# A change to a kernel

A Trainium2 kernel in raw Bass. Each change is traced through the code before it is run; then its result is given, and at the end why.

## The inputs

From the reference program:

~~~python
D_MODEL = 1024
BATCH = 1
SEQ = 2048
DEPTH = 1
M_HEADS = 4
M_DH = D_MODEL // 8
M_W = M_HEADS * M_DH
M_CHUNK = 64
CONV_K = 4
F_HEADS = 8
F_DH = D_MODEL // 16
F_W = F_HEADS * F_DH
Q_BLOCK = 128
D_MIX = M_W + F_W
EPS = 1e-6
SPLITS = (M_W, M_W, M_W, M_W, M_W, M_HEADS, M_HEADS,
          F_W, F_W, F_W, F_W, F_HEADS)
SPLIT_IDX = [int(s) for s in np.cumsum(SPLITS)[:-1]]
D_IN = int(sum(SPLITS))
kernel_name = "hymba_mlstm_fox_adaln_layer"
_drawn_inputs = setup_inputs
def setup_inputs(seed: int = 0) -> dict:
    key = jax.random.key(seed)
    ks = jax.random.split(key, 16)
    f32 = jnp.float32
    x = jax.random.normal(ks[0], (BATCH, SEQ, D_MODEL), f32)
    c = jax.random.normal(ks[1], (BATCH, D_MODEL), f32)
    norm_g = 1.0 + 0.02 * jax.random.normal(ks[2], (DEPTH, D_MODEL), f32)
    w_ada = 0.5 * D_MODEL ** -0.5 * jax.random.normal(ks[3], (DEPTH, D_MODEL, 3 * D_MODEL), f32)
    b_ada = 0.02 * jax.random.normal(ks[4], (DEPTH, 3 * D_MODEL), f32)
    w_in = D_MODEL ** -0.5 * jax.random.normal(ks[5], (DEPTH, D_MODEL, D_IN), f32)
    conv_w = CONV_K ** -0.5 * jax.random.normal(ks[6], (DEPTH, CONV_K, 2 * M_W), f32)
    conv_b = 0.01 * jax.random.normal(ks[7], (DEPTH, 2 * M_W), f32)
    b_igate = 0.1 * jax.random.normal(ks[8], (DEPTH, M_HEADS), f32)
    b_fgate_m = (jnp.linspace(3.0, 6.0, M_HEADS, dtype=f32)[None, :]
                 + 0.1 * jax.random.normal(ks[9], (DEPTH, M_HEADS), f32))
    mlstm_norm_g = 1.0 + 0.02 * jax.random.normal(ks[10], (DEPTH, M_W), f32)
    b_fgate_f = (jnp.linspace(1.0, 5.0, F_HEADS, dtype=f32)[None, :]
                 + 0.1 * jax.random.normal(ks[11], (DEPTH, F_HEADS), f32))
    fox_qnorm_g = 1.0 + 0.02 * jax.random.normal(ks[12], (DEPTH, F_DH), f32)
    fox_knorm_g = 1.0 + 0.02 * jax.random.normal(ks[13], (DEPTH, F_DH), f32)
    w_out = D_MIX ** -0.5 * jax.random.normal(ks[14], (DEPTH, D_MIX, D_MODEL), f32)
    return {"x": x, "c": c, "norm_g": norm_g, "w_ada": w_ada, "b_ada": b_ada,
            "w_in": w_in, "conv_w": conv_w, "conv_b": conv_b, "b_igate": b_igate,
            "b_fgate_m": b_fgate_m, "mlstm_norm_g": mlstm_norm_g, "b_fgate_f": b_fgate_f,
            "fox_qnorm_g": fox_qnorm_g, "fox_knorm_g": fox_knorm_g, "w_out": w_out}
def setup_inputs(seed=0):
    import zlib
    import numpy as np
    out = dict(_drawn_inputs(seed))
    spreads = {}
    factors = {'norm_g': 6.396,
     'b_ada': 2.937,
     'conv_b': 64.0,
     'b_igate': 64.0,
     'mlstm_norm_g': 29.023,
     'fox_qnorm_g': 8.0,
     'fox_knorm_g': 8.0}
    for name, (base, spread) in spreads.items():
        noise = np.random.default_rng([zlib.crc32(name.encode()), seed]).standard_normal(out[name].shape)
        drawn = base * np.exp(spread * noise) if base else spread * noise
        out[name] = __import__('jax').numpy.asarray(drawn.astype(out[name].dtype))
    for name, factor in factors.items():
        out[name] = (out[name] * factor).astype(out[name].dtype)
    return out
~~~

## The kernel

This version passes the check below. Parts that the changes do not touch are left out, as marked.

~~~python
import math
from contextlib import ExitStack
import concourse.bass as bass
from concourse import mybir
F32 = mybir.dt.float32
F32R = mybir.dt.float32r
ALU = mybir.AluOpType
ACT = mybir.ActivationFunctionType
AX_X = mybir.AxisListType.X
P = 128
D_MODEL = 1024
SEQ = 2048
EPS = 1e-6
KT = D_MODEL // P
TT = SEQ // P
NB = 512
TB = SEQ // NB
M_HEADS, M_DH = 4, 128
F_HEADS, F_DH = 8, 64
M_W, F_W = M_HEADS * M_DH, F_HEADS * F_DH
CONV_K = 4
M_GATES = 5 * M_W
F_Q = M_GATES + 2 * M_HEADS
F_GATES = F_Q + 4 * F_W
D_IN = F_GATES + F_HEADS
M_TILES = 5 * M_W // P
F_TILES = 4 * F_W // P
U_TILES = M_TILES + F_TILES
HEADS_IN_TILE = P // F_DH
PARAM_ROWS = (CONV_K + 1) * 2 * M_HEADS + 2 + M_HEADS
CHUNK = 128
CHUNKS = SEQ // CHUNK
A_FV, A_MV, A_MO, A_MQ, A_MK, A_MZ, A_FZ = (i * M_HEADS for i in range(7))
COL_G, COL_WS, COL_EM, GATE_COLS = 0, 32, 64, 64 + M_HEADS
NORM_GAIN = (CONV_K + 1) * 2 * M_HEADS + 2
EXP_MAX = 88.0
MASKED = -1e30
ROW_I, ROW_F, ROW_FF = 0, 32, 64
def modulate_and_project(nc, a, scratch, keep):
    with ExitStack() as ctx:
        def sb(name, shape, dt=F32):
            return ctx.enter_context(nc.sbuf_tensor("a_" + name, shape, dt))
        def sem(name):
# ... lines 44 to 259 stand in the diff
            u_psum = sem("u_psum")
            half_free = sem("half_free")
            param_psum = sem("param_psum")
            gain_ready = sem("gain_ready")
            u_copied = sem("u_copied")
            squared = sem("squared")
# ... lines 266 to 268 left out
            mean_ready = sem("mean_ready")
            inverse_ready = sem("inverse_ready")
            root_ready = sem("root_ready")
            stage_hi = sem("stage_hi")
            sigmoid_ready = sem("sigmoid_ready")
            conv_started = sem("conv_started")
# ... lines 275 to 283 stand in the diff
            assert END == U_TILES and G % 2 == 0
# ... lines 285 to 317 stand in the diff
                    pool.wait_ge(finished, j + 4)
                    pool.dma_start(out, sb_view).then_inc(stored, 16)
                with pool.Fori(0, (TURN - NORM)) as n:
                    store(scratch["qkT"][:, bass.ds(n * P, P), :].rearrange("s p c -> p s c"), n + NORM, stage[:, :, :])
                with pool.Fori(0, END - TURN) as n:
                    store(scratch["arrays"][bass.ds(n * P, P), :], n + TURN, stage[:, 0, :])
# ... lines 324 to 339 stand in the diff
                    part = wg_land[:, :, first:first + count]
                    hi = wg_hi[:, :, row:row + count]
# ... lines 342 to 349 stand in the diff
                dve.tensor_copy(stage[0:ROW_FF + F_HEADS, 0, :],
                                ps_u[0:ROW_FF + F_HEADS, 1].rearrange("p b n -> p (b n)")).then_inc(half_free, 1)
                dve.wait_ge(half_free, 2)
                dve.sem_inc(finished, 1)
                def begin(par, n, j, split=True):
                    dve.wait_ge(u_psum, j + 2)
                    if split:
                        split_w(par, n + 1, j + 2)
# ... lines 358 to 360 left out
                with dve.Fori(0, (TURN - NORM) // 2) as n:
                    for par in range(2):
# ... lines 363 to 365 left out
                        dve.tensor_scalar(inv_rms[:, :], ps_u[:, par, 0, 0:TT * HEADS_IN_TILE], EPS, None,
                                          ALU.add).then_inc(mean_ready, 1)
                        dve.wait_ge(mean_ready, j + 1)
                        dve.reciprocal(inv_rms[:, :], inv_rms[:, :]).then_inc(inverse_ready, 1)
# ... lines 370 to 374 left out
                        dve.scalar_tensor_tensor(out=u_copy[:, par, :], in0=u_copy[:, par, :],
                                                 scalar=qk_gain[:, bass.ds(j, 1)], in1=flat(par),
                                                 op0=ALU.mult, op1=ALU.mult).then_inc(half_free, 1)
# ... lines 378 to 383 left out
                with dve.Fori(0, (CONV - TURN) // 2) as n:
                    for par in range(2):
# ... lines 386 to 391 left out
                        dve.sem_inc(half_free, 1)
                for kind, factor in ((0, 1.0), (1, float(M_DH) ** -0.5)):
                    with dve.Fori(0, G // 2) as n:
                        for par in range(2):
# ... lines 396 to 399 left out
                            for s in range(1, CONV_K):
                                dve.scalar_tensor_tensor(
                                    out=work[:, s:], in0=u_copy[:, par, 0:SEQ - s],
                                    scalar=params[:, bass.ds(i + (CONV_K - 1 - s) * 2 * G, 1)],
                                    in1=work[:, s:], op0=ALU.mult, op1=ALU.add).then_inc(tap_done, 1)
                                dve.wait_ge(tap_done, i * (CONV_K - 1) + s)
                                if s == 1:
                                    dve.sem_inc(half_free, 1)
                            dve.wait_ge(sigmoid_ready, i + 1)
                            dve.wait_ge(stored, (j + 1) * 16)
                            dve.scalar_tensor_tensor(out=stage[:, 0, :], in0=work[:, :], scalar=factor,
                                                     in1=stage[:, 1, :], op0=ALU.mult, op1=ALU.mult).then_inc(finished, 1)
                def silu(par, n, j, split):
# ... lines 413 to 417 left out
                    dve.sem_inc(half_free, 1)
                with dve.Fori(0, (END - SILU) // 2 - 1) as n:
# ... lines 420 to 423 left out
            @block.tensor
            def _(pe):
                def project(par, j, hi, lo, post=()):
                    for k in range(KT):
                        for b in range(TB):
                            cols = slice(b * NB, (b + 1) * NB)
                            pe.matmul(ps_u[:, par, b, :], hi[:, k, :], h_hi[:, k, cols], start=(k == 0), stop=False)
                            pe.matmul(ps_u[:, par, b, :], hi[:, k, :], h_lo[:, k, cols], start=False, stop=False)
                        for b in range(TB):
                            cols = slice(b * NB, (b + 1) * NB)
                            ins = pe.matmul(ps_u[:, par, b, :], lo[:, k, :], h_hi[:, k, cols],
                                            start=False, stop=(k == KT - 1))
                        for at, step in post:
                            if k == at:
# ... lines 438 to 444 stand in the diff
                    pe.wait_ge(squared, j + 1)
                    for t in range(TT):
                        ins = pe.matmul(ps_u[:, par, 0, t * HEADS_IN_TILE:(t + 1) * HEADS_IN_TILE],
                                        work[:, t * P:(t + 1) * P], head_mean[:, :], start=True, stop=True)
                    ins.then_inc(means_psum, 1)
                def turn(par, source):
                    view = ps_u[:, par].rearrange("p b (t n) -> p (b t) n", n=P)
                    for t in range(TT):
                        ins = pe.transpose(view[:, t, :], source[:, t * P:(t + 1) * P], ident[:, :])
                    ins.then_inc(post_psum, 1)
                def turned_norms(par, j):
                    pe.wait_ge(spread, j + 1)
                    turn(par, work)
# ... lines 458 to 465 stand in the diff
                project(1, 0, wg_hi[:, :, :], wg_lo[:, :, :])
                tile(0, 0)
                with pe.Fori(0, (TURN - NORM) // 2) as n:
                    tile(1, n * 2 + 1, ((2, head_means), (5, turned_norms)))
                    tile(0, n * 2 + 2, ((2, head_means), (5, turned_norms)))
                with pe.Fori(0, (CONV - TURN) // 2) as n:
                    tile(1, n * 2 + 1 + TURN, ((2, turned),))
                    tile(0, n * 2 + 2 + TURN, ((2, turned),))
                with pe.Fori(0, (END - CONV) // 2 - 1) as n:
# ... lines 475 to 477 left out
            @block.scalar
            def _(act):
                def copy(par, j, func=ACT.Copy):
# ... lines 481 to 487 left out
                act.activation(qk_gain[:, 0:G], params[:, 40:41].broadcast_to([P, G]), ACT.Copy,
                               scale=float(F_DH) ** -0.5)
                act.activation(qk_gain[:, G:2 * G], params[:, 41:42].broadcast_to([P, G]), ACT.Copy).then_inc(gain_ready, 1)
                with act.Fori(0, (TURN - NORM) // 2) as n:
                    for par in range(2):
# ... lines 493 to 497 left out
                        act.activation(inv_rms[:, :], inv_rms[:, :], ACT.Sqrt).then_inc(root_ready, 1)
# ... lines 499 to 502 left out
                with act.Fori(0, G // 2) as n:
                    for par in range(2):
                        copy(par, n * 2 + par + TURN + 2 * G, ACT.Sigmoid).then_inc(u_copied, 1)
                with act.Fori(0, G) as n:
                    for par in range(2):
# ... lines 508 to 510 left out
                        act.activation(work[:, :], flat(par), ACT.Identity,
                                       bias=params[:, bass.ds(i + CONV_K * 2 * G, 1)],
                                       scale=params[:, bass.ds(i + (CONV_K - 1) * 2 * G, 1)]).then_inc(conv_started, 1)
# ... lines 514 to 521 left out
def gate_rows(nc, a, scratch, keep):
    with ExitStack() as ctx:
        def sb(name, shape, dt=F32):
            return ctx.enter_context(nc.sbuf_tensor("g_" + name, shape, dt))
        def sem(name):
            return ctx.enter_context(nc.semaphore("g_" + name))
        R = ROW_FF + F_HEADS
        I, F, FF = slice(ROW_I, ROW_I + M_HEADS), slice(ROW_F, ROW_F + M_HEADS), slice(ROW_FF, ROW_FF + F_HEADS)
        LOGS = slice(0, R)
        pre = sb("pre", [R, SEQ])
        bias = sb("bias", [R, 1])
# ... lines 533 to 543 left out
        ident = sb("ident", [P, P])
        ps = ctx.enter_context(nc.psum_tensor("g_ps", [P, CHUNKS, P], F32))
        landed = sem("landed")
        zeroed = sem("zeroed")
        ident_ready = sem("ident_ready")
# ... lines 549 to 555 left out
        block = ctx.enter_context(nc.Block())
        @block.sync
        def _(sp):
            sp.dma_start(pre[:, :], scratch["gate_rows"]).then_inc(landed, 16)
            sp.wait_ge(step["bias_zero"], 1)
            for rows, name in ((I, "b_igate"), (F, "b_fgate_m"), (FF, "b_fgate_f")):
                sp.dma_start(bias[rows, :], a[name].rearrange("b h -> h b")).then_inc(landed, 16)
            sp.wait_ge(step["neg_sum_ready"], 1)
            sp.dma_start(scratch["f_negF"], neg_sum[FF, :]).then_inc(step["stored"], 16)
            sp.wait_ge(step["g_max_ready"], 1)
            sp.dma_start(scratch["m_G"], g_max[:, :]).then_inc(step["stored"], 16)
            sp.wait_ge(step["m_prev_ready"], 1)
            sp.dma_start(scratch["m_prev"], m_prev[:, :]).then_inc(step["stored"], 16)
            sp.wait_ge(step["exponentials"], 3)
            sp.dma_start(scratch["m_decay"], decay[:, :]).then_inc(step["stored"], 16)
            sp.wait_ge(step["stored"], 4 * 16)
        @block.gpsimd
        def _(pool):
            pool.memset(ident[:, :], 0.0).then_inc(zeroed, 1)
            pool.wait_ge(zeroed, 1)
            pool.affine_select(out=ident[:, :], in_=ident[:, :], compare_op=ALU.not_equal, fill=1.0, base=0,
                               pattern=[[-1, P]], channel_multiplier=1).then_inc(ident_ready, 1)
            pool.memset(columns[:, :], 0.0).then_inc(zeroed, 1)
            pool.memset(carried[:, :], 0.0).then_inc(zeroed, 1)
            pool.memset(keep_on[:, :], 1.0).then_inc(zeroed, 1)
            pool.wait_ge(zeroed, 4)
            pool.memset(chunked(keep_on[F, :])[:, :, 0:1], 0.0).then_inc(reset_ready, 1)
        @block.scalar
        def _(act):
            act.preload_act_table_set("natural_log_exp_and_others")
            act.wait_ge(step["biased"], 1)
            act.activation(log_f[LOGS, :], pre[LOGS, :], ACT.Abs).then_inc(step["magnitude"], 1)
            act.wait_ge(step["magnitude"], 1)
            act.activation(log_f[LOGS, :], log_f[LOGS, :], ACT.Exp, scale=-1.0).then_inc(step["exp_neg"], 1)
            act.wait_ge(step["exp_neg"], 1)
            act.activation(log_f[LOGS, :], log_f[LOGS, :], ACT.Ln, bias=1.0).then_inc(step["log1p"], 1)
            act.wait_ge(step["differences"], 3)
            act.activation(columns[COL_WS:COL_WS + M_HEADS, :], columns[COL_WS:COL_WS + M_HEADS, :],
                           ACT.Exp).then_inc(step["exponentials"], 1)
            act.activation(columns[COL_EM:COL_EM + M_HEADS, :], columns[COL_EM:COL_EM + M_HEADS, :],
                           ACT.Exp).then_inc(step["exponentials"], 1)
            act.activation(decay[:, :], decay[:, :], ACT.Exp).then_inc(step["exponentials"], 1)
        @block.vector
        def _(dve):
# ... lines 600 to 640 left out
        def _(pe):
            pe.wait_ge(ident_ready, 1)
            pe.wait_ge(step["exponentials"], 3)
            for c in range(CHUNKS):
                ins = pe.transpose(ps[:, c, 0:GATE_COLS], columns[:, c * CHUNK:(c + 1) * CHUNK],
                                   ident[0:GATE_COLS, 0:GATE_COLS])
            ins.then_inc(step["turned"], 1)
def forgetting_heads(nc, a, scratch, w_land):
    with ExitStack() as ctx:
        def sb(name, shape, dt=F32):
            return ctx.enter_context(nc.sbuf_tensor("f_" + name, shape, dt))
        def psum(name, shape):
            return ctx.enter_context(nc.psum_tensor("f_" + name, shape, F32))
        def sem(name):
            return ctx.enter_context(nc.semaphore("f_" + name))
# ... lines 656 to 674 left out
        ident = sb("ident", [P, P])
# ... lines 676 to 680 left out
        ps_t = psum("ps_t", [P, 2, 2, NB])
        ps_o = psum("ps_o", [P, NB])
        ps_x = psum("ps_x", [P, NB])
        zeroed = sem("zeroed")
        const_ready = sem("const_ready")
# ... lines 686 to 700 left out
        inv_ready = sem("inv_ready")
# ... lines 702 to 704 left out
        w_landed = sem("w_landed")
# ... lines 706 to 728 left out
        block = ctx.enter_context(nc.Block())
        @block.sync
        def _(sp):
# ... lines 732 to 777 left out
        def _(pool):
            pool.memset(ident[:, :], 0.0).then_inc(zeroed, 1)
            pool.memset(mask[:, :], 0.0).then_inc(zeroed, 1)
            pool.memset(fold[:, :], 0.0).then_inc(zeroed, 1)
            pool.wait_ge(zeroed, 3)
            pool.affine_select(out=ident[:, :], in_=ident[:, :], compare_op=ALU.not_equal, fill=1.0, base=0,
                               pattern=[[-1, P]], channel_multiplier=1).then_inc(const_ready, 1)
            pool.affine_select(out=mask[:, :], in_=mask[:, :], compare_op=ALU.is_ge, fill=MASKED, base=0,
                               pattern=[[-1, P]], channel_multiplier=1).then_inc(const_ready, 1)
            for h in range(2):
                pool.wait_ge(const_ready, 2 + h)
                pool.affine_select(out=fold[:, :], in_=fold[:, :], compare_op=ALU.not_equal, fill=1.0,
                                   base=-h * F_DH, pattern=[[-1, F_DH]], channel_multiplier=1).then_inc(const_ready, 1)
        @block.tensor
        def _(pe):
# ... lines 793 to 795 left out
            def pair_of_heads(n, last_pair):
# ... lines 797 to 810 left out
                def turn(g, p):
                    h, J = ORDER[g % LAST]
                    at = pairs_before(g, p)
                    for r in range(QT):
                        if p == 0:
                            pe.wait_ge(exp_ready, n * ALL_ROWS + g * QT + r + 1)
                        for e in range(2):
                            kt = 2 * p + e
                            if r * P >= columns_of(J, kt):
                                ins = pe.transpose(ps_t[:, at % 2, e, r * P:(r + 1) * P],
                                                   probs[:, g % 2, r, kt * P:(kt + 1) * P], ident[:, :])
                    ins.then_inc(t_psum, 1)
                def product(g, p):
# ... lines 824 to 832 left out
                    for e in range(2):
                        kt = 2 * p + e
                        first = columns_of(J, kt)
# ... lines 836 to 887 left out
        def _(dve):
# ... lines 889 to 893 left out
            def pair_of_heads(n, last_pair):
# ... lines 895 to 910 left out
                def odd(g, p):
                    h, J = ORDER[g % LAST]
                    at = pairs_before(g, p)
                    first = columns_of(J, 2 * p + 1)
# ... lines 915 to 1007 left out
def memory_heads_and_output(nc, a, scratch, keep, w_land, out):
    with ExitStack() as ctx:
        def sb(name, shape, dt=F32):
            return ctx.enter_context(nc.sbuf_tensor("m_" + name, shape, dt))
        def psum(name, shape):
            return ctx.enter_context(nc.psum_tensor("m_" + name, shape, F32))
        def sem(name):
            return ctx.enter_context(nc.semaphore("m_" + name))
        H, W = M_HEADS, M_DH + 1
# ... lines 1017 to 1024 left out
        w_in = sb("w_in", [P, 2, H, CHUNK])
# ... lines 1026 to 1036 left out
        rstd = sb("rstd", [P, H])
        normed = sb("normed", [P, H, M_DH])
        ident = sb("ident", [P, P])
# ... lines 1040 to 1042 left out
        gate = sb("gate", [P, D_MODEL])
# ... lines 1044 to 1047 left out
        update = sb("update", [P, 2, D_MODEL])
# ... lines 1049 to 1051 left out
        ps_m = psum("ps_m", [P, 3, NB])
# ... lines 1053 to 1059 left out
        zeroed = sem("zeroed")
        const_ready = sem("const_ready")
        state_zero = sem("state_zero")
        rows_landed = sem("rows_landed")
        landed = [sem(f"landed{i}") for i in range(2)]
        late_landed = [sem(f"late_landed{i}") for i in range(2)]
        x_landed = [sem(f"x_landed{i}") for i in range(2)]
# ... lines 1067 to 1078 left out
        inv_ready = sem("inv_ready")
# ... lines 1080 to 1085 left out
        rstd_ready = sem("rstd_ready")
# ... lines 1087 to 1097 left out
        LOADS, LATE_LOADS, ROW_LOADS = 5, 2, 3
        block = ctx.enter_context(nc.Block())
# ... lines 1100 to 1114 left out
            def load_x(par, c):
                sp.dma_start(x_in[:, par, :], a["x"][0, bass.ds(c * CHUNK, CHUNK), :]).then_inc(x_landed[par], 16)
# ... lines 1117 to 1203 left out
            def turn(c):
                pe.wait_ge(normed_ready, c + 1)
                for h in range(H):
                    ins = pe.transpose(ps_y[:, h, :], normed[:, h, :], ident[:, :])
                ins.then_inc(y_psum, 1)
# ... lines 1209 to 1350 left out
            def high(par, n, c):
                act.wait_ge(y_ready, c + 1)
                act.wait_ge(late_landed[par], (n + 1) * LATE_LOADS * 16)
                act.activation(y_hi[:, par], y[:, par], ACT.Copy).then_inc(yhi_ready, 1)
# ... lines 1355 to 1371 left out
def layer(nc, a, out):
    def dram(name, shape):
        return nc.dram_tensor("scratch_" + name, shape, F32).ap()
    scratch = {
        "gate": dram("gate", (P, D_MODEL)),
        "gate_rows": dram("gate_rows", (ROW_FF + F_HEADS, SEQ)),
        "qkT": dram("qkT", (2, 2 * F_W, SEQ)),
        "arrays": dram("arrays", (7 * M_W, SEQ)),
        "f_negF": dram("f_negF", (F_HEADS, SEQ)),
# ... lines 1381 to 1385 left out
    with ExitStack() as ctx:
        keep = {
            "params": ctx.enter_context(nc.sbuf_tensor("params", [P, PARAM_ROWS], F32)),
            "gate_cols": ctx.enter_context(nc.sbuf_tensor("gate_cols", [P, CHUNKS, GATE_COLS], F32)),
            "eps": ctx.enter_context(nc.sbuf_tensor("eps", [P, 1], F32)),
            "qk_gain": ctx.enter_context(nc.sbuf_tensor("qk_gain", [P, 2 * M_HEADS], F32)),
# ... lines 1392 to 1394 left out
        w_land = ctx.enter_context(nc.sbuf_tensor("w_land", [P, KT, D_MODEL], F32))
# ... lines 1396 to 1412 left out
~~~

## The check

Each version is built for the chip and then run in the instruction-level simulator with its race detector on. The run must end, and the outputs must be finite and agree with the reference within bounds. A version can fail by a data race, a semaphore race, a deadlock, NaN or inf, wrong values, a read of memory that it has not written, or a refusal by the build. The simulator fills memory that was never written with NaN and refuses most reads of bytes that still belong to an earlier tile.

## Change 1, to the kernel above

~~~diff
--- before.py
+++ after.py
@@ -44,216 +44,232 @@
             return ctx.enter_context(nc.semaphore("a_" + name))
         UN = 4
         WP = 256
-        AR = 4
+        AR = 3
         PIECES = 3 * D_MODEL // WP
-        COL_PIECES = 2 * D_MODEL // WP
-        assert PIECES % AR == 0 and COL_PIECES % AR == 0
-        H_SLOTS = 2
+        ROW_PIECES = 2 * D_MODEL // WP
+        HALF = NB // WP
+        T_SLOTS = 2
         params, qk_gain = keep["params"], keep["qk_gain"]
         h_hi = sb("h_hi", [P, KT, SEQ], F32R)
         h_lo = sb("h_lo", [P, KT, SEQ], F32R)
+        ident = sb("ident", [P, P])
+        head_mean = sb("head_mean", [P, HEADS_IN_TILE])
+        par_rows = sb("par_rows", [PARAM_ROWS, P])
+        w_land = sb("w_land", [P, 2, KT, P])
+        wg_land = sb("wg_land", [P, KT, 2 * M_HEADS + F_HEADS])
+        w_view = a["w_in"][0].rearrange("(k p) n -> p k n", p=P)
+        param_landed = sem("param_landed")
         with ExitStack() as early:
             def esb(name, shape, dt=F32):
                 return early.enter_context(nc.sbuf_tensor("a0_" + name, shape, dt))
             x_ring = esb("x_ring", [P, UN, D_MODEL])
             w_ring = esb("w_ring", [P, AR, KT, WP])
-            h_part = esb("h_part", [P, 2, KT, P])
-            vec_rows = esb("vec_rows", [4 * KT, P])
-            vec_cols = esb("vec_cols", [P, 4 * KT])
+            mod = esb("mod", [P, 3, D_MODEL])
+            gain = esb("gain", [P, D_MODEL])
+            c_rows = esb("c_rows", [KT, P])
+            c_cols = esb("c_cols", [P, KT])
             c_wide = esb("c_wide", [P, KT, P])
-            ident = esb("ident", [P, P])
-            mod_a = esb("mod_a", [P, KT])
-            mod_b = esb("mod_b", [P, KT])
-            scale1 = esb("scale1", [P, KT])
-            b_gate = esb("b_gate", [P, D_MODEL])
             sumsq = esb("sumsq", [P, TT])
-            meansq = esb("meansq", [P, TT])
-            inv_ms = esb("inv_ms", [P, TT])
+            rms = esb("rms", [P, TT])
             rstd = esb("rstd", [P, TT])
             junk = esb("junk", [P, D_MODEL])
-            ps_t = early.enter_context(nc.psum_tensor("a0_ps_t", [P, 2, KT, P], F32))
+            ps_t = early.enter_context(nc.psum_tensor("a0_ps_t", [P, T_SLOTS, KT, P], F32))
             ps_v = early.enter_context(nc.psum_tensor("a0_ps_v", [P, NB], F32))
-            ps_m = early.enter_context(nc.psum_tensor("a0_ps_m", [P, NB], F32))
-            ps_g = early.enter_context(nc.psum_tensor("a0_ps_g", [P, NB], F32))
-            vec_landed = sem("vec_landed")
-            bgate_landed = sem("bgate_landed")
+            ps_m = early.enter_context(nc.psum_tensor("a0_ps_m", [P, 2, NB], F32))
+            c_landed = sem("c_landed")
+            rows_landed = sem("rows_landed")
             x_landed = [sem(f"x_landed{u}") for u in range(UN)]
             w_landed = [sem(f"w_landed{u}") for u in range(AR)]
+            prefetched = sem("prefetched")
             w_used = sem("w_used")
             zeroed = sem("zeroed")
+            eps_ready = sem("eps_ready")
             ident_ready = sem("ident_ready")
-            vec_transposed = sem("vec_transposed")
-            vec_ready = sem("vec_ready")
-            cwide_ready = sem("cwide_ready")
-            scale1_done = sem("scale1_done")
+            c_transposed = sem("c_transposed")
+            c_ready = sem("c_ready")
+            c_wide_ready = sem("c_wide_ready")
+            mod_psum = sem("mod_psum")
             mod_ready = sem("mod_ready")
-            gate_psum = sem("gate_psum")
-            gate_taken = sem("gate_taken")
+            gain_done = sem("gain_done")
             gate_stored = sem("gate_stored")
             sumsq_ready = sem("sumsq_ready")
-            meansq_ready = sem("meansq_ready")
-            inv_ready = sem("inv_ready")
+            rms_ready = sem("rms_ready")
             rstd_ready = sem("rstd_ready")
             x_scaled = sem("x_scaled")
+            x_shifted = sem("x_shifted")
             xt_psum = sem("xt_psum")
-            xt_taken = sem("xt_taken")
-            hi_ready = sem("hi_ready")
+            h_hi_ready = sem("h_hi_ready")
             split_done = sem("split_done")
             block = early.enter_context(nc.Block())
             @block.sync
             def _(sp):
-                sp.dma_start(vec_rows[0:KT, :], a["c"].rearrange("b (k p) -> (b k) p", p=P)).then_inc(vec_landed, 16)
-                sp.dma_start(vec_rows[KT:2 * KT, :],
-                             a["norm_g"].rearrange("b (k p) -> (b k) p", p=P)).then_inc(vec_landed, 16)
-                sp.dma_start(vec_rows[2 * KT:4 * KT, :],
-                             a["b_ada"].rearrange("b (k p) -> (b k) p", p=P)[0:2 * KT, :]).then_inc(vec_landed, 16)
-                with sp.Fori(0, TT // UN) as n:
+                ada_view = a["w_ada"][0].rearrange("(k p) n -> p k n", p=P)
+                def load_piece(u, q):
+                    sp.dma_start(w_ring[:, u], ada_view[:, :, bass.ds(q * WP, WP)]).then_inc(w_landed[u], 16)
+                def load_x(u, t):
+                    sp.dma_start(x_ring[:, u, :], a["x"][0, bass.ds(t * P, P), :]).then_inc(x_landed[u], 16)
+                sp.dma_start(c_rows[:, :], a["c"].rearrange("b (k p) -> (b k) p", p=P)).then_inc(c_landed, 16)
+                for u in range(AR):
+                    load_piece(u, u)
+                sp.dma_start(mod[:, :, :].rearrange("p s d -> p (s d)"),
+                             a["b_ada"][0:1, :].broadcast_to([P, 3 * D_MODEL])).then_inc(rows_landed, 16)
+                sp.dma_start(gain[:, :], a["norm_g"][0:1, :].broadcast_to([P, D_MODEL])).then_inc(rows_landed, 16)
+                for u in range(2):
+                    load_x(u, u)
+                with sp.Fori(0, PIECES // AR - 1) as n:
+                    for u in range(AR):
+                        sp.wait_ge(w_used, n * AR + u + 1)
+                        load_piece(u, n * AR + u + AR)
+                for u in range(2, UN):
+                    load_x(u, u)
+                with sp.Fori(0, TT // UN - 1) as n:
                     for u in range(UN):
                         sp.wait_ge(xt_psum, n * UN + u + 1)
-                        sp.dma_start(x_ring[:, u, :],
-                                     a["x"][0, bass.ds((n * UN + u) * P, P), :]).then_inc(x_landed[u], 16)
-                sp.dma_start(b_gate[:, :],
-                             a["b_ada"][0:1, 2 * D_MODEL:3 * D_MODEL].broadcast_to([P, D_MODEL])).then_inc(bgate_landed, 16)
-                sp.wait_ge(gate_taken, PIECES - COL_PIECES)
-                sp.dma_start(scratch["gate"], b_gate[:, :]).then_inc(gate_stored, 16)
+                        load_x(u, n * UN + u + UN)
+                sp.dma_start(wg_land[:, :, 0:2 * M_HEADS], w_view[:, :, M_GATES:F_Q]).then_inc(prefetched, 16)
+                sp.dma_start(wg_land[:, :, 2 * M_HEADS:], w_view[:, :, F_GATES:D_IN]).then_inc(prefetched, 16)
+                for par in range(2):
+                    sp.dma_start(w_land[:, par], w_view[:, :, F_Q + par * P:F_Q + (par + 1) * P]).then_inc(prefetched, 16)
+                sp.wait_ge(mod_ready, 6)
+                sp.dma_start(scratch["gate"], mod[:, 2, :]).then_inc(gate_stored, 16)
                 sp.wait_ge(gate_stored, 16)
+                sp.wait_ge(prefetched, 64)
             @block.gpsimd
             def _(pool):
-                w_view = a["w_ada"][0].rearrange("(k p) n -> p k n", p=P)
                 pool.memset(ident[:, :], 0.0).then_inc(zeroed, 1)
-                pool.wait_ge(zeroed, 1)
+                pool.memset(head_mean[:, :], 0.0).then_inc(zeroed, 1)
+                pool.wait_ge(zeroed, 2)
                 pool.affine_select(out=ident[:, :], in_=ident[:, :], compare_op=ALU.not_equal, fill=1.0, base=0,
                                    pattern=[[-1, P]], channel_multiplier=1).then_inc(ident_ready, 1)
-                with pool.Fori(0, PIECES // AR) as n:
-                    for u in range(AR):
-                        pool.wait_ge(w_used, n * AR + u + 1)
-                        pool.dma_start(w_ring[:, u], w_view[:, :, bass.ds((n * AR + u) * WP, WP)]).then_inc(w_landed[u], 16)
+                for h in range(HEADS_IN_TILE):
+                    part = slice(h * F_DH, (h + 1) * F_DH)
+                    pool.wait_ge(ident_ready, h + 1)
+                    pool.memset(head_mean[part, h:h + 1], 1.0 / F_DH).then_inc(ident_ready, 1)
+                pool.dma_start(par_rows[0:32, :], a["conv_w"][0].rearrange("k (j p) -> (k j) p", p=P)).then_inc(param_landed, 16)
+                pool.dma_start(par_rows[32:40, :], a["conv_b"].rearrange("b (j p) -> (b j) p", p=P)).then_inc(param_landed, 16)
+                for h in range(HEADS_IN_TILE):
+                    part = slice(h * F_DH, (h + 1) * F_DH)
+                    pool.dma_start(par_rows[40:41, part], a["fox_qnorm_g"][:, :]).then_inc(param_landed, 16)
+                    pool.dma_start(par_rows[41:42, part], a["fox_knorm_g"][:, :]).then_inc(param_landed, 16)
+                pool.dma_start(par_rows[42:46, :],
+                               a["mlstm_norm_g"].rearrange("b (j p) -> (b j) p", p=P)).then_inc(param_landed, 16)
+                pool.wait_ge(mod_ready, 2)
+                with pool.Fori(0, TT // UN) as n:
+                    for u in range(UN):
+                        pool.wait_ge(x_scaled, n * UN + u + 1)
+                        pool.tensor_tensor(out=x_ring[:, u, :], in0=x_ring[:, u, :], in1=mod[:, 0, :], op=ALU.add
+                                           ).then_inc(x_shifted, 1)
+                pool.wait_ge(param_landed, 7 * 16)
             @block.scalar
             def _(act):
                 act.preload_act_table(ACT.Sqrt)
-                act.sem_inc(xt_taken, H_SLOTS)
-                def rms(n, u, t):
+                act.wait_ge(eps_ready, 1)
+                def root_mean_square(n, u, t):
                     act.wait_ge(x_landed[u], (n + 1) * 16)
                     act.activation(junk[:, :], x_ring[:, u, :], ACT.Square,
                                    accum_out=sumsq[:, bass.ds(t, 1)]).then_inc(sumsq_ready, 1)
-                    act.wait_ge(inv_ready, t + 1)
-                    act.activation(rstd[:, bass.ds(t, 1)], inv_ms[:, bass.ds(t, 1)], ACT.Sqrt).then_inc(rstd_ready, 1)
-                def modulated(u, t):
-                    act.wait_ge(xt_psum, t + 1 + UN)
-                    act.wait_ge(split_done, t + 1)
-                    for k in range(KT):
-                        ins = act.activation(h_part[:, u % 2, k, :], ps_t[:, u % 2, k, :], ACT.Identity,
-                                             bias=mod_b[:, k:k + 1], scale=mod_a[:, k:k + 1])
-                    ins.then_inc(xt_taken, 1)
-                rms(0, 0, 0)
-                act.wait_ge(mod_ready, 2)
+                    act.wait_ge(sumsq_ready, t + 1)
+                    act.activation(rms[:, bass.ds(t, 1)], sumsq[:, bass.ds(t, 1)], ACT.Sqrt,
+                                   bias=keep["eps"][:, 0:1], scale=1.0 / D_MODEL).then_inc(rms_ready, 1)
+                def high(u, t):
+                    act.wait_ge(xt_psum, t + 1)
+                    act.activation(h_hi[:, :, bass.ds(t * P, P)], ps_t[:, u % 2], ACT.Copy).then_inc(h_hi_ready, 1)
+                for t in range(2):
+                    root_mean_square(0, t, t)
                 with act.Fori(0, TT // UN - 1) as n:
                     for u in range(UN):
-                        rms(n + (u + 1) // UN, (u + 1) % UN, n * UN + u + 1)
-                        modulated(u, n * UN + u)
+                        root_mean_square(n + (u + 2) // UN, (u + 2) % UN, n * UN + u + 2)
+                        high(u, n * UN + u)
+                for u in range(UN):
+                    if u + 2 < UN:
+                        root_mean_square(TT // UN - 1, u + 2, TT - UN + u + 2)
+                    high(u, TT - UN + u)
+            @block.vector
+            def _(dve):
+                dve.memset(keep["eps"][:, :], EPS).then_inc(eps_ready, 1)
+                dve.sem_inc(split_done, T_SLOTS)
+                dve.wait_ge(c_transposed, 1)
+                dve.tensor_copy(c_cols[:, :], ps_v[:, 0:KT]).then_inc(c_ready, 1)
+                dve.wait_ge(c_ready, 1)
+                dve.tensor_copy(c_wide[:, :, :], c_cols[:, :].unsqueeze(2).broadcast_to([P, KT, P])
+                                ).then_inc(c_wide_ready, 1)
+                def add_bias(i):
+                    dve.wait_ge(mod_psum, i + 1)
+                    part = mod[:, i // 2, (i % 2) * NB:(i % 2 + 1) * NB]
+                    dve.tensor_add(part, ps_m[:, i % 2, :], part).then_inc(mod_ready, 1)
+                def scale(u, t):
+                    dve.wait_ge(rms_ready, t + 1)
+                    dve.reciprocal(rstd[:, bass.ds(t, 1)], rms[:, bass.ds(t, 1)]).then_inc(rstd_ready, 1)
+                    dve.wait_ge(rstd_ready, t + 1)
+                    dve.scalar_tensor_tensor(out=x_ring[:, u, :], in0=x_ring[:, u, :], scalar=rstd[:, bass.ds(t, 1)],
+                                             in1=gain[:, :], op0=ALU.mult, op1=ALU.mult).then_inc(x_scaled, 1)
+                def low(u, t):
+                    dve.wait_ge(h_hi_ready, t + 1)
+                    dve.tensor_sub(h_lo[:, :, bass.ds(t * P, P)], ps_t[:, u % 2],
+                                   h_hi[:, :, bass.ds(t * P, P)].bitcast(F32)).then_inc(split_done, 1)
+                dve.wait_ge(rows_landed, 32)
+                for i in range(4):
+                    add_bias(i)
+                dve.wait_ge(mod_ready, 4)
+                dve.scalar_tensor_tensor(out=gain[:, :], in0=mod[:, 1, :], scalar=1.0, in1=gain[:, :],
+                                         op0=ALU.add, op1=ALU.mult).then_inc(gain_done, 1)
+                dve.wait_ge(gain_done, 1)
+                scale(0, 0)
+                with dve.Fori(0, TT // UN - 1) as n:
+                    for u in range(UN):
+                        scale((u + 1) % UN, n * UN + u + 1)
+                        low(u, n * UN + u)
                 for u in range(UN):
                     if u + 1 < UN:
-                        rms(TT // UN - 1, u + 1, TT - UN + u + 1)
-                    modulated(u, TT - UN + u)
-            @block.vector
-            def _(dve):
-                dve.sem_inc(split_done, H_SLOTS)
-                dve.wait_ge(vec_transposed, 1)
-                dve.tensor_copy(vec_cols[:, :], ps_v[:, 0:4 * KT]).then_inc(vec_ready, 1)
-                dve.wait_ge(vec_ready, 1)
-                dve.tensor_copy(c_wide[:, :, :],
-                                vec_cols[:, 0:KT].unsqueeze(2).broadcast_to([P, KT, P])).then_inc(cwide_ready, 1)
-                def normalised(u, t):
-                    dve.wait_ge(sumsq_ready, t + 1)
-                    dve.tensor_scalar(meansq[:, bass.ds(t, 1)], sumsq[:, bass.ds(t, 1)], 1.0 / D_MODEL, EPS,
-                                      ALU.mult, ALU.add).then_inc(meansq_ready, 1)
-                    dve.wait_ge(meansq_ready, t + 1)
-                    dve.reciprocal(inv_ms[:, bass.ds(t, 1)], meansq[:, bass.ds(t, 1)]).then_inc(inv_ready, 1)
-                    dve.wait_ge(rstd_ready, t + 1)
-                    dve.tensor_scalar(x_ring[:, u, :], x_ring[:, u, :], rstd[:, bass.ds(t, 1)], None,
-                                      ALU.mult).then_inc(x_scaled, 1)
-                def split(u, t):
-                    dve.wait_ge(xt_taken, t + 1 + H_SLOTS)
-                    dve.tensor_copy(h_hi[:, :, bass.ds(t * P, P)], h_part[:, u % 2]).then_inc(hi_ready, 1)
-                    dve.wait_ge(hi_ready, t + 1)
-                    dve.tensor_sub(h_lo[:, :, bass.ds(t * P, P)], h_part[:, u % 2],
-                                   h_hi[:, :, bass.ds(t * P, P)].bitcast(F32)).then_inc(split_done, 1)
-                normalised(0, 0)
-                dve.wait_ge(w_used, AR + COL_PIECES)
-                dve.tensor_scalar(scale1[:, :], ps_m[:, KT:2 * KT], 1.0, None, ALU.add).then_inc(scale1_done, 1)
-                dve.wait_ge(scale1_done, 1)
-                dve.tensor_add(scale1[:, :], scale1[:, :], vec_cols[:, 3 * KT:4 * KT]).then_inc(scale1_done, 1)
-                dve.wait_ge(scale1_done, 2)
-                dve.tensor_mul(mod_a[:, :], scale1[:, :], vec_cols[:, KT:2 * KT]).then_inc(mod_ready, 1)
-                dve.tensor_add(mod_b[:, :], ps_m[:, 0:KT], vec_cols[:, 2 * KT:3 * KT]).then_inc(mod_ready, 1)
-                with dve.Fori(0, TT // UN - 1) as n:
-                    for u in range(UN):
-                        normalised((u + 1) % UN, n * UN + u + 1)
-                        split(u, n * UN + u)
-                for u in range(UN):
-                    if u + 1 < UN:
-                        normalised(u + 1, TT - UN + u + 1)
-                    split(u, TT - UN + u)
-                dve.wait_ge(bgate_landed, 16)
-                for q in range(PIECES - COL_PIECES):
-                    dve.wait_ge(gate_psum, q + 1)
-                    part = b_gate[:, q * WP:(q + 1) * WP]
-                    dve.tensor_add(part, ps_g[:, 0:WP], part).then_inc(gate_taken, 1)
+                        scale(u + 1, TT - UN + u + 1)
+                    low(u, TT - UN + u)
+                for i in range(4, 6):
+                    add_bias(i)
             @block.tensor
             def _(pe):
-                pe.sem_inc(xt_psum, UN)
-                pe.sem_inc(w_used, AR)
-                pe.wait_ge(vec_landed, 48)
+                pe.wait_ge(c_landed, 16)
                 pe.wait_ge(ident_ready, 1)
-                pe.transpose(ps_v[:, 0:4 * KT], vec_rows[:, :], ident[0:4 * KT, 0:4 * KT]).then_inc(vec_transposed, 1)
-                pe.wait_ge(vec_ready, 1)
-                for q in range(COL_PIECES):
-                    pe.wait_ge(w_landed[q % AR], (q // AR + 1) * 16)
-                    for j in range(WP // P):
-                        col = q * (WP // P) + j
-                        for k in range(KT):
-                            ins = pe.matmul(ps_m[:, col:col + 1], w_ring[:, q % AR, k, j * P:(j + 1) * P],
-                                            vec_cols[:, k:k + 1], start=(k == 0), stop=(k == KT - 1))
-                    ins.then_inc(w_used, 1)
-                with pe.Fori(0, TT // UN) as n:
+                pe.transpose(ps_v[:, 0:KT], c_rows[:, :], ident[0:KT, 0:KT]).then_inc(c_transposed, 1)
+                pe.wait_ge(c_wide_ready, 1)
+                def multiply(q, ks):
+                    if ks[0] == 0:
+                        pe.wait_ge(w_landed[q % AR], (q // AR + 1) * 16)
+                        if q % HALF == 0 and q >= 2 * HALF:
+                            pe.wait_ge(mod_ready, q // HALF - 1)
+                    for k in ks:
+                        ins = pe.matmul(ps_m[:, q // HALF % 2, q % HALF * WP:(q % HALF + 1) * WP], c_wide[:, k, :],
+                                        w_ring[:, q % AR, k, :], start=(k == 0), stop=(k == KT - 1))
+                    if ks[-1] == KT - 1:
+                        ins.then_inc(w_used, 1)
+                        if q % HALF == HALF - 1:
+                            pe.sem_inc(mod_psum, 1)
+                def turn(u, t):
+                    pe.wait_ge(x_shifted, t + 1)
+                    pe.wait_ge(split_done, t + 1)
+                    for k in range(KT):
+                        ins = pe.transpose(ps_t[:, u % 2, k, :], x_ring[:, u, k * P:(k + 1) * P], ident[:, :])
+                    ins.then_inc(xt_psum, 1)
+                for q in range(ROW_PIECES):
+                    multiply(q, range(KT))
+                for t in range(2 * (PIECES - ROW_PIECES)):
+                    multiply(ROW_PIECES + t // 2, range(t % 2 * KT // 2, (t % 2 + 1) * KT // 2))
+                    turn(t % UN, t)
+                with pe.Fori(2 * (PIECES - ROW_PIECES) // UN, TT // UN) as n:
                     for u in range(UN):
-                        t = n * UN + u
-                        pe.wait_ge(x_scaled, t + 1)
-                        pe.wait_ge(xt_taken, t + 1)
-                        for k in range(KT):
-                            ins = pe.transpose(ps_t[:, u % 2, k, :], x_ring[:, u, k * P:(k + 1) * P], ident[:, :])
-                        ins.then_inc(xt_psum, 1)
-                pe.wait_ge(cwide_ready, 1)
-                for q in range(COL_PIECES, PIECES):
-                    pe.wait_ge(w_landed[q % AR], (q // AR + 1) * 16)
-                    if q > COL_PIECES:
-                        pe.wait_ge(gate_taken, q - COL_PIECES)
-                    for k in range(KT):
-                        ins = pe.matmul(ps_g[:, 0:WP], c_wide[:, k, :], w_ring[:, q % AR, k, :],
-                                        start=(k == 0), stop=(k == KT - 1))
-                    ins.then_inc(gate_psum, 1)
+                        turn(u, n * UN + u)
         with ExitStack() as late:
             def lsb(name, shape, dt=F32):
                 return late.enter_context(nc.sbuf_tensor("a1_" + name, shape, dt))
-            w_land = lsb("w_land", [P, 2, KT, P])
             w_hi = lsb("w_hi", [P, 2, KT, P], F32R)
             w_lo = lsb("w_lo", [P, 2, KT, P], F32R)
-            wg_land = lsb("wg_land", [P, KT, 2 * M_HEADS + F_HEADS])
             wg_hi = lsb("wg_hi", [P, KT, P], F32R)
             wg_lo = lsb("wg_lo", [P, KT, P], F32R)
             u_copy = lsb("u_copy", [P, 2, SEQ])
             work = lsb("work", [P, SEQ])
             stage = lsb("stage", [P, 2, SEQ])
-            head_mean = lsb("head_mean", [P, HEADS_IN_TILE])
             inv_rms = lsb("inv_rms", [P, TT * HEADS_IN_TILE])
-            ident = lsb("ident", [P, P])
-            par_rows = lsb("par_rows", [PARAM_ROWS, P])
             ps_u = late.enter_context(nc.psum_tensor("a1_ps_u", [P, 2, TB, NB], F32))
             w_landed = [sem(f"wi_landed{u}") for u in range(2)]
-            wg_landed = sem("wg_landed")
-            param_landed = sem("param_landed")
-            const_zeroed = sem("const_zeroed")
-            const_ready = sem("const_ready")
             hi_ready = sem("w_hi_ready")
             w_split = sem("w_split")
             wg_split = sem("wg_split")
@@ -275,9 +291,8 @@
             tap_done = sem("tap_done")
             finished = sem("finished")
             stored = sem("stored")
-            w_view = a["w_in"][0].rearrange("(k p) n -> p k n", p=P)
             G = M_HEADS
-            LOADS = ((0, 3 * G, F_Q), (3 * G, 2 * G, 2 * M_W), (5 * G, 2 * G, 0), (7 * G, G, 4 * M_W),
+            LOADS = ((2, 3 * G - 2, F_Q + 2 * P), (3 * G, 2 * G, 2 * M_W), (5 * G, 2 * G, 0), (7 * G, G, 4 * M_W),
                      (8 * G, G, F_Q + 3 * F_W))
             NORM, TURN, CONV, SILU = 0, 2 * G, 5 * G, 7 * G
             END = 9 * G
@@ -285,33 +300,14 @@
             block = late.enter_context(nc.Block())
             @block.sync
             def _(sp):
-                sp.dma_start(wg_land[:, :, 0:2 * M_HEADS], w_view[:, :, M_GATES:F_Q]).then_inc(wg_landed, 16)
-                sp.dma_start(wg_land[:, :, 2 * M_HEADS:], w_view[:, :, F_GATES:D_IN]).then_inc(wg_landed, 16)
                 for first, count, column in LOADS:
                     with sp.Fori(0, count // 2) as n:
                         for par in range(2):
-                            sp.wait_ge(w_split, n * 2 + par + first + 1)
+                            sp.wait_ge(w_split, n * 2 + par + first - 1)
                             sp.dma_start(w_land[:, par],
                                          w_view[:, :, bass.ds((n * 2 + par) * P + column, P)]).then_inc(w_landed[par], 16)
             @block.gpsimd
             def _(pool):
-                pool.memset(ident[:, :], 0.0).then_inc(const_zeroed, 1)
-                pool.memset(head_mean[:, :], 0.0).then_inc(const_zeroed, 1)
-                pool.wait_ge(const_zeroed, 2)
-                pool.affine_select(out=ident[:, :], in_=ident[:, :], compare_op=ALU.not_equal, fill=1.0, base=0,
-                                   pattern=[[-1, P]], channel_multiplier=1).then_inc(const_ready, 1)
-                for h in range(HEADS_IN_TILE):
-                    part = slice(h * F_DH, (h + 1) * F_DH)
-                    pool.wait_ge(const_ready, h + 1)
-                    pool.memset(head_mean[part, h:h + 1], 1.0 / F_DH).then_inc(const_ready, 1)
-                pool.dma_start(par_rows[0:32, :], a["conv_w"][0].rearrange("k (j p) -> (k j) p", p=P)).then_inc(param_landed, 16)
-                pool.dma_start(par_rows[32:40, :], a["conv_b"].rearrange("b (j p) -> (b j) p", p=P)).then_inc(param_landed, 16)
-                for h in range(HEADS_IN_TILE):
-                    part = slice(h * F_DH, (h + 1) * F_DH)
-                    pool.dma_start(par_rows[40:41, part], a["fox_qnorm_g"][:, :]).then_inc(param_landed, 16)
-                    pool.dma_start(par_rows[41:42, part], a["fox_knorm_g"][:, :]).then_inc(param_landed, 16)
-                pool.dma_start(par_rows[42:46, :],
-                               a["mlstm_norm_g"].rearrange("b (j p) -> (b j) p", p=P)).then_inc(param_landed, 16)
                 pool.wait_ge(finished, 1 + 2)
                 pool.dma_start(scratch["gate_rows"], stage[0:ROW_FF + F_HEADS, 0, :]).then_inc(stored, 16)
                 def store(out, j, sb_view):
@@ -324,16 +320,15 @@
                 pool.wait_ge(stored, (END + 1) * 16)
             @block.vector
             def _(dve):
-                dve.sem_inc(w_split, 2)
                 dve.sem_inc(finished, 2)
                 def split_w(par, n, j):
-                    dve.wait_ge(w_landed[par], (n + 1) * 16)
+                    if n is not None:
+                        dve.wait_ge(w_landed[par], n * 16)
                     dve.tensor_copy(w_hi[:, par], w_land[:, par]).then_inc(hi_ready, 1)
                     dve.wait_ge(hi_ready, j + 1)
                     dve.tensor_sub(w_lo[:, par], w_land[:, par], w_hi[:, par].bitcast(F32)).then_inc(w_split, 1)
                 dve.memset(wg_hi[:, :, :].bitcast(F32), 0.0).then_inc(wg_split, 1)
                 dve.memset(wg_lo[:, :, :].bitcast(F32), 0.0).then_inc(wg_split, 1)
-                dve.wait_ge(wg_landed, 32)
                 dve.wait_ge(wg_split, 2)
                 for n, (row, first, count) in enumerate(((ROW_I, 0, M_HEADS), (ROW_F, M_HEADS, M_HEADS),
                                                          (ROW_FF, 2 * M_HEADS, F_HEADS))):
@@ -342,8 +337,8 @@
                     dve.tensor_copy(hi, part).then_inc(wg_split, 1)
                     dve.wait_ge(wg_split, 3 + 2 * n)
                     dve.tensor_sub(wg_lo[:, :, row:row + count], part, hi.bitcast(F32)).then_inc(wg_split, 1)
-                split_w(0, 0, 0)
-                split_w(1, 0, 1)
+                split_w(0, None, 0)
+                split_w(1, None, 1)
                 dve.wait_ge(param_psum, 1)
                 dve.tensor_copy(params[:, :], ps_u[:, 0, 0, 0:PARAM_ROWS]).then_inc(half_free, 1)
                 dve.wait_ge(u_psum, 1)
@@ -438,7 +433,7 @@
                                 step(1 - par, j - 1)
                     ins.then_inc(u_psum, 1)
                 def tile(par, j, post=()):
-                    pe.wait_ge(w_split, j + 3)
+                    pe.wait_ge(w_split, j + 1)
                     pe.wait_ge(half_free, j + 1)
                     project(par, j, w_hi[:, par], w_lo[:, par], post)
                 def head_means(par, j):
@@ -458,8 +453,6 @@
                 def turned(par, j):
                     pe.wait_ge(u_copied, j + 1)
                     turn(par, u_copy[:, par])
-                pe.wait_ge(const_ready, 3)
-                pe.wait_ge(param_landed, 7 * 16)
                 pe.transpose(ps_u[:, 0, 0, 0:PARAM_ROWS], par_rows[:, :],
                              ident[0:PARAM_ROWS, 0:PARAM_ROWS]).then_inc(param_psum, 1)
                 pe.wait_ge(wg_split, 8)
~~~

### Trace

**1. Hunks in order.**
- Constants: `AR` 4 to 3, `PIECES` 12, `ROW_PIECES` 8, `HALF` 2, `T_SLOTS` 2.
- `ident`, `head_mean`, `par_rows`, `w_land`, `wg_land` move from the late stack to the outer one.
- Early buffers: `mod`, `gain`, `c_rows`, `c_cols`, `rms` are new; `h_part`, `b_gate`, `vec_*`, `mod_a/b` go. PSUM is `ps_t` (4 banks), `ps_v` (1), `ps_m` (2).
- SP loads the pieces, the rows and x, prefetches `wg_land` and two `w_land` tiles, and stores the gate.
- Pool builds the constants, loads `par_rows` and adds the shift to `x_ring`.
- ACT computes rms and `h_hi`; DVE adds biases, scales x and writes `h_lo`; PE multiplies pieces and transposes x.
- Late: `LOADS` starts at tile 2, `w_split` loses its initial 2, and the waits for constants and parameters are removed.

**2. Space.** Outer: `h_hi` and `h_lo` 131072, `ident` 512, `head_mean` 8, `par_rows` 512, `w_land` 8192, `wg_land` 512. Early: `x_ring` 16384, `w_ring` 24576, `mod` 12288, `gain` 4096, `c_rows` 512, `c_cols` 32, `c_wide` 4096, three small arrays 192, `junk` 4096. The sum is 207080. The printed `keep` entries add 184 + 4352 + 4 + 32 = 4572, giving 211652 against about 208 KiB. The late total is 206472 + 4572 = 211044, as before. The early stack peaks 608 bytes above that, with about 1,200 left. The 32 KiB `w_land` of `layer` cannot be live here, since the old late stack would not have fitted with it. Lines 1392 to 1394 are left out; nothing printed shows an overflow. PSUM uses 7 of 8 banks.

**3. Does the weight ring deadlock?** SP issues pieces 0..2, then x0 and x1, then waits `w_used` 1..9 for pieces 3..11, and only then loads x2 and x3. PE finishes pieces 0..7 (`w_used` 8). At t=0 it does the first half of piece 8 and `turn(0,0)`; at t=1 the second half, giving `w_used` 9, then `turn(1,1)`. `turn(0,0)` needs `x_shifted` 1 and `split_done` 1. DVE gave `split_done` 2 at the start, and x0 was loaded before the loop. ACT's first loop trip waits for x2, but turns 0 and 1 do not need `high`. After `w_used` 9, SP loads piece 11, x2 and x3. `turn(2,2)` waits for `split_done` 3, which `low(0,0)` supplies after ACT's `high(0,0)`. The cycle never closes. The last trip, t=15, waits `split_done` 16 = 2 + 14 lows, which fits two slots.

**4. x ring hazards.** ACT's Square reads a slot; DVE scales it after `rms_ready`, Pool adds `mod[:, 0, :]` after `x_scaled`, PE reads after `x_shifted`, and SP reloads after `xt_psum`. Each handoff has its semaphore on the producing instruction. Pool's operands are all SBUF. `pool.wait_ge(mod_ready, 2)` covers halves 0 and 1, exactly the shift row.

**5. ps_t.** Slot `u % 2` is 8·128·4 = 4096 bytes, two whole banks. `high` reads after `xt_psum`, `low` after `h_hi_ready`, and the next transpose there waits for `low`. ACT and DVE therefore do not meet in one bank.

**6. ps_m reuse.** Half i is bank i % 2, with pieces in columns 0:256 and 256:512. The second piece's start clears bits over the bank, but the first piece has finished accumulating. For q=4 PE waits `mod_ready` 1, q=6 waits 2, q=8 waits 3, q=10 waits 4. Each is the bias add of the bank's previous half, so overwriting is guarded.

**7. ps_m reading.** Is the final matmul complete when DVE reads? DVE does `dve.wait_ge(mod_psum, i + 1)` and then `dve.tensor_add(part, ps_m[:, i % 2, :], part)`. The producer is:
`ins.then_inc(w_used, 1)` followed by `pe.sem_inc(mod_psum, 1)`.
Only `w_used` rides on the matmul. `mod_psum` is raised by a separate semaphore operation. The Trainium skill's PSUM page classes semaphore operations as sequencer instructions: the sequencer waits only until earlier instructions are dispatched, so such an increment can fire with the matmul still in flight; the increment belongs on the producing matmul.

**8. Does another line close it?** After piece 1, k=7 carries `w_used` 2, and PE raises `mod_psum` to 1 with no `pe.wait_ge(w_used, 2)` between. DVE may then read bank 0 while the last matmuls write columns 256:512. DVE's other waits before `add_bias(0)` are `rows_landed` 32 and the earlier `c_transposed` and `c_ready`; none follows piece 1's completion. The kernel's printed uses elsewhere show the contrast: `dve.wait_ge(half_free, 2)` stands before `dve.sem_inc(finished, 1)`, and `dve.wait_ge(tap_done, ...)` before `dve.sem_inc(half_free, 1)`. Here that wait is missing, for all six halves. The initial credits such as `dve.sem_inc(split_done, T_SLOTS)` signal no computation and are harmless. The read is unordered with a PSUM write.

**9. The gate store and block end.** SP waits `mod_ready` 6, `gate_stored` 16 and `prefetched` 64 (four DMAs). Pool waits `param_landed` 112 (seven DMAs). Through `mod_ready` 6 SP's end follows the last DVE, ACT, PE transpose and Pool work. The old late stack reused early bytes with no other wait, so the block boundary already carried that ordering; the late reads of `par_rows`, `wg_land` and `head_mean` follow it.

**10. Late counts.** `split_w(0, None, 0)` raises `w_split` to 1 and tile 0 waits 1. SP loads tile 2 at `w_split` ≥ 1, when tile 0 has been split. Tile 12 waits 11, the split of tile 10. In `begin`, n=0 splits tile 2 on `w_landed` 16, its slot's first late load. The later loops' calls are left out, but the drop by one matches the prefetch.

**11. Weighing.** Space, slots, counts and the late handoff hold on the printed lines. The one open access is DVE's read of `ps_m` on a signal not tied to matmul completion, met at the first `add_bias(0)`. A detector that follows completion should report it as a data race, a PSUM bank conflict. The remaining doubt is whether the simulator treats PE's standalone increment as ordered after the matmul. The forecast is a data race.

Verdict before the run: it fails with a data race (chance of passing: 17 in 100).

### Result

The version failed with a data race.

~~~text
PsumBankConflict: PSUM bank conflict (core 0): DVE READ(a0_ps_m) and the earlier PE WRITE(a0_ps_m) both use PSUM bank 5, partitions 0-31, and nothing orders them: the earlier instruction is PE instruction #17 and engine DVE is only synchronized with PE instructions through #1.
Prior Instruction I-507 :  PE Matmult out=[dt.float32@a0_ps_m_set+256:[[1024, 128], [1, 256]]] in=[dt.float32@a0_w_ring_set+3840:[[6144, 128], [1, 256]], dt.float32@a0_c_wide_set+896:[[1024, 128], [1, 128]]] start_tensor_calc=False stop_tensor_calc=True tile_size=(128, 128) tile_position=(0, 0)  update:S[a_w_used]++1
Current Instruction I-347 : DVE TensorTensor wait:S[a_mod_psum]>=1 out=[dt.float32@a0_mod_set:[[3072, 128], [1, 512]]] in=[dt.float32@a0_ps_m_set:[[1024, 128], [1, 512]], dt.float32@a0_mod_set:[[3072, 128], [1, 512]]] op=AluOpType.add  update:S[a_mod_ready]++1
~~~

## Trying a fix

Steps 7 and 8 found this: I-507, piece 1's last matmul, carries only `w_used`; I-347, `add_bias(0)`, waits only on `mod_psum`, so bank 5 is unordered. Waiting on `w_used` at `(i + 1) * HALF` ties every half to its completed matmuls, without stalling PE.

~~~diff
--- before.py
+++ after.py
@@ -89,5 +89,4 @@
             c_ready = sem("c_ready")
             c_wide_ready = sem("c_wide_ready")
-            mod_psum = sem("mod_psum")
             mod_ready = sem("mod_ready")
             gain_done = sem("gain_done")
@@ -195,5 +194,5 @@
                                 ).then_inc(c_wide_ready, 1)
                 def add_bias(i):
-                    dve.wait_ge(mod_psum, i + 1)
+                    dve.wait_ge(w_used, (i + 1) * HALF)
                     part = mod[:, i // 2, (i % 2) * NB:(i % 2 + 1) * NB]
                     dve.tensor_add(part, ps_m[:, i % 2, :], part).then_inc(mod_ready, 1)
@@ -242,6 +241,4 @@
                     if ks[-1] == KT - 1:
                         ins.then_inc(w_used, 1)
-                        if q % HALF == HALF - 1:
-                            pe.sem_inc(mod_psum, 1)
                 def turn(u, t):
                     pe.wait_ge(x_shifted, t + 1)
~~~

Each piece raises `w_used` once on its last matmul, so the six adds wait for 2, 4, 6, 8, 10 and 12, the last equal to `PIECES`. SP already waits on the same rising count while PE runs ahead, so no semaphore race is expected. PE's bank-reuse waits still need only earlier adds, so no cycle forms. The remaining risk is a later fault that the early stop hid, likely in the late counts or the removed waits. Chance of passing: 85 in 100.

The patched version failed with a data race.

~~~text
RaceCondition: Serialization hazard (Pool instruction with Q7 core 0 writing SBUF partitions 64-79 then Pool instruction with Q7 core 4 writing SBUF partitions 64-79): the earlier instruction is Pool instruction #10 and engine Pool is only synchronized with Pool instructions through #9 when the current instruction issues; two Q7 cores both reading, or both writing, the same 16 SBUF partitions at the same time can corrupt data and hang the Pool engine (seen on trn2 hardware). Make the Pool engine wait for the earlier instruction's completion before it issues the current one.
Earlier instruction:
I-173 :  PL Memset wait:S[a_ident_ready]>=2 out=[dt.float32@a_head_mean_set+129:[[2, 64], [1, 1]]] mode=Const constant=1015021568  update:S[a_ident_ready]++1
Current instruction:
[cut]
~~~

### A second try, on top of the first

The first fault is gone, and one that it hid now shows. Pool instruction #10, I-173, is the `h = 1` memset of `head_mean`. It starts at partition 64, so core 0 writes partitions 64-79. The current instruction is cut; the only Pool compute printed next is the `tensor_tensor` on `x_ring`, whose 128 partitions give 64-79 to core 4. The memset waited for `ident_ready` 2 and raises it to 3, but Pool's later waits, `mod_ready` 2 and `x_scaled`, do not follow it. The old late block had no Pool compute after this memset; the change moved it in front of the shift. Pool must wait for `ident_ready` 3, one select plus two memsets. Before the loop suffices, since the loop's operands all start at partition 0.

~~~diff
--- before.py
+++ after.py
@@ -153,4 +153,5 @@
                 pool.dma_start(par_rows[42:46, :],
                                a["mlstm_norm_g"].rearrange("b (j p) -> (b j) p", p=P)).then_inc(param_landed, 16)
+                pool.wait_ge(ident_ready, HEADS_IN_TILE + 1)
                 pool.wait_ge(mod_ready, 2)
                 with pool.Fori(0, TT // UN) as n:
~~~

The wait is for 3, the final value of `ident_ready`, raised only by Pool's three constant instructions, so it completes the memset and cannot deadlock or race with a later increment. The shifts then use the same partition-to-core mapping on every trip. No buffer changes size. What remains is a fault further on that both stops hid, likely in the x handoffs or the late counts; the trace and a recount found none there. Chance of passing: 85 in 100.

The patched version passed the check.

The message of the first patched run shows the `ps_m` conflict gone, and the pass confirms both waits together; the patched version was not run on a chip. The patch cures both faults: DVE's wait now rides on the matmul, and Pool's follows the memset. It gives up no part of the change. The waits of `add_bias(4)` and `add_bias(5)` were not tested alone. No printed line shows another place to mend.

## Why change 1 failed

Two rules decide. A sequencer's semaphore operation, with no wait for the matmul's completion and no drain before it, is no completion signal for the matmul (the Trainium skill's PSUM page). Before the change DVE's reads of `ps_m` and `ps_g` waited on `w_used` and `gate_psum`, each carried by a matmul.

Consecutive Pool instructions are no barrier between Q7 cores (the Trainium skill's GPSIMD page), and a Pool compute instruction counts its cores from its operand's start partition. Two cores both reading, or both writing, the same partitions therefore need a wait or a drain between the two instructions. Before the change no printed Pool compute followed the `head_mean` memset in its block.

By the PSUM page a chip could be harmed too by the first fault: TensorE writing and VectorE reading one bank and quadrant together raises `PSUM_COLLISION`, with mostly wrong data for the reader. The hazard of two Q7 cores is real on trn2 as well.

The trace in hindsight. The forecast was right. Steps 7 and 8 decided the first fault, and the result settles the doubt in step 11 about the standalone increment.

Step 8's "for all six halves" is true of the missing wait, but only four of the reads are exposed: `add_bias(4)` and `add_bias(5)` follow `low` for t=15, which follows transposes issued after piece 11, and matmuls complete in program order.

Step 11's "The one open access" is false. The run of the first patch showed a second one, between Pool's last `head_mean` memset and a later Pool instruction. Step 4 followed the semaphores between engines but not the order among Pool's own instructions, whose operands start at different partitions. The patched version adds the wait for `ident_ready` 3.

Steps 2 and 10 touch left-out lines and say so.

To carry over. When a change has another engine read a matmul's PSUM result, check that the increment it waits for rides on the last matmul or a later one, or on an instruction, a separate `sem_inc` or another engine's included, that stands behind a wait for that matmul's completion or, on PE, behind a drain.
